# A change to a kernel

A Trainium2 kernel in raw Bass. Each change is traced through the code before it is run; then its result is given, and at the end why.

## The inputs

From the reference program:

~~~python
D_MODEL = 1024
BATCH = 1
SEQ = 512
DEPTH = 2
GRID_W = 64
CTX_LEN = 256
N_MIXERS = 2
NORM_EPS = 1e-6
MLA_HEADS = 8
QK_NOPE = 128
QK_ROPE = 64
V_DIM = 128
Q_LORA = 256
KV_LORA = 128
MLA_WIDTH = MLA_HEADS * V_DIM
MLA_IN_WIDTH = Q_LORA + KV_LORA + QK_ROPE + MLA_WIDTH
ROPE_AXIS_DIM = QK_ROPE // 2
ROPE_THETA = 10000.0
Q_BLOCK = 128
FOURIER_WIDTH = D_MODEL
FOURIER_GROUPS = 8
FOURIER_GROUP_DIM = FOURIER_WIDTH // FOURIER_GROUPS
N_MLA_LAYERS = (DEPTH + 1) // 2
N_FOURIER_LAYERS = DEPTH // 2
ADA_STD = 0.5 * D_MODEL ** -0.5
DEPTH_2 = 1
MOBA_HEADS = 8
MOBA_HEAD_DIM = 64
MOBA_BLOCK = 256
MOBA_TOPK = 3
MOBA_Q_CHUNK = 32
GLA_HEADS = 4
GLA_DK = D_MODEL // 2 // GLA_HEADS
GLA_DV = D_MODEL // GLA_HEADS
GLA_GATE_RANK = 16
GLA_GATE_TAU = 16.0
GLA_CHUNK = 64
T5_BUCKETS = 32
T5_MAX_DIST = 128
D_FF = 4 * D_MODEL
EPS = 1e-6
MOBA_WIDTH = MOBA_HEADS * MOBA_HEAD_DIM
GLA_K_WIDTH = GLA_HEADS * GLA_DK
GLA_V_WIDTH = GLA_HEADS * GLA_DV
D_IN = sum(IN_SPLIT_SIZES)
def setup_inputs(seed=0):
    out = dict(first_inputs(seed))
    for name, value in second_inputs(seed + 1).items():
        if name != "x":
            out[name + "_2"] = value
    return out
def setup_inputs(seed=0):
    import zlib
    import numpy as np
    out = dict(_drawn_inputs(seed))
    spreads = {}
    factors = {'ctx': 7.263,
     'norm_g': 8.0,
     'b_ada': 3.451,
     'mla_g_qa': 8.0,
     'mla_g_kva': 8.0,
     'moba_q_norm_g_2': 8.0,
     'moba_k_norm_g_2': 8.0,
     'gla_gate_bias_2': 4.037,
     'gla_out_norm_g_2': 3.493,
     't5_bias_2': 3.232}
    for name, (base, spread) in spreads.items():
        noise = np.random.default_rng([zlib.crc32(name.encode()), seed]).standard_normal(out[name].shape)
        drawn = base * np.exp(spread * noise) if base else spread * noise
        out[name] = jnp.asarray(drawn.astype(out[name].dtype))
    for name, factor in factors.items():
        out[name] = (out[name] * factor).astype(out[name].dtype)
    return out
~~~

## The kernel

This version passes the check below. Parts that the changes do not touch are left out, as marked.

~~~python
import math
from contextlib import ExitStack
import numpy as np
import concourse.bass as bass
from concourse import mybir
P = 128
T = 512
TC = 256
TK = T + TC
D = 1024
KC = D // P
TT = T // P
# ... lines 13 to 35 left out
A0, G1, HD, MO, FG, FZ, FO, MV, MK, MS, BM, GK, GG, BG, WO, FF = (
# ... lines 37 to 93 left out
def build(nc, d):
# ... lines 95 to 99 left out
    with ctx:
# ... lines 101 to 116 left out
        IDENT = at("ident", 152, [P, P])
# ... lines 118 to 120 left out
        ONES = at("ones", 153, [P, P])
# ... lines 122 to 128 left out
        RSC = at("row_rstd", 154.6875, [P, 8])
# ... lines 130 to 139 left out
        UCH = at("uc_hi", 88, [P, KC, TC], f32r)
        UCL = at("uc_lo", 96, [P, KC, TC], f32r)
        DIAG = at("rstd_diag", 168, [P, TT, P])
        AROW = [at(f"ada_row{n}", 164 - 2 * n, [2, T]) for n in range(2)]
        AROW += [at("ada_row2", 166, [4, T]), at("ada_row3", 204, [2, T])]
        XSQ = at("x_squares", 104, [P, KC, T])
        CSQ = at("ctx_squares", 104, [P, KC, TC])
# ... lines 147 to 153 left out
        CRSTD = at("ctx_rstd", 170, [P, TC])
        XSUM, CSUM = at("x_square_sum", 171, [P, T]), at("ctx_square_sum", 173, [P, TC])
        CTX = at("ctx_features", 174, [P, KC, TC])
# ... lines 157 to 191 left out
        def m_slot(q):
            return slice(P * (q * (q + 1) // 2), P * ((q + 1) * (q + 2) // 2))
# ... lines 194 to 200 left out
        def low_parts(m):
            return [(QLO[m], slice(0, T))] if m < MH - 1 else [(QLO7[0], slice(0, 3 * P)), (QLO7[1], slice(3 * P, T))]
        def low_block(m, q):
            return QLO[m][:, q * P:(q + 1) * P] if m < MH - 1 else QLO7[0][:, q * P:(q + 1) * P] if q < 3 else QLO7[1][:]
        HEAD_ROWS = (slice(0, MD), slice(MD, 2 * MD))
# ... lines 206 to 242 left out
        PB = ctx.enter_context(nc.psum_tensor("psum", [P, 8 * T], f32))
        def bank(b, n=T, o=0):
            return PB[:, b * T + o:b * T + o + n]
# ... lines 246 to 278 left out
        in_sum = sem("x_then_ctx_square_sum")
        q_hi1 = sem("second_quarter_hi")
        in_sq = sem("x_then_ctx_squares")
        f_add, ADDED0 = sem("ff_added"), 0
        q_lo1, mod_done = sem("second_quarter_lo_then_rstd_diag"), sem("mod0_done_then_down_hi")
        ada_row = sem("ada_rows_copied")
        u0_e, u0_hi, u0_lo = sem("u0_e"), sem("u0_hi"), sem("u0_lo")
        spread_mm = sem("bias_then_sums_and_rstd_spread")
        bias_row = sem("bias_row_done_then_down_lo_by_vector")
        bias_out = sem("bias_stored")
        link_s = sem("vector_steps")
# ... lines 290 to 295 left out
        kv_raw = [sem("kv_up_loaded0"), sem("kv_up_loaded1")]
# ... lines 297 to 301 left out
        norm = {k: sem(f"norm_{k}") for k in ("h", "sq", "acc", "ss", "sqrt", "rstd", "e", "hi", "lo")}
        HALVES = (slice(0, HALF), slice(HALF, T))
        N0 = 4 + 2 * 4
        def so_far(n, k):
            if n == 0:
                return 0
            first = {"acc": N0 + 2, "h": N0, "sq": N0, "ss": 2, "sqrt": 2, "rstd": 2}.get(k, 2 * KC)
            return first + {"acc": KC + 2, "ss": 1, "sqrt": 1, "rstd": 1}.get(k, KC) * (n - 1)
# ... lines 310 to 405 left out
        def unit_out(j, u):
            if u == TURNED:
                return PB[:, T:T + TK]
            if u == K_CTX:
                return bank(0 if j else 7, TC)
# ... lines 411 to 420 left out
        K_GAIN = slice(ROW["k_norm"], ROW["k_norm"] + 1)
# ... lines 422 to 430 left out
        def _(sp):
# ... lines 432 to 443 left out
            def load_tile(t0, i, j, src, k, per=4):
                if t0 or j >= 2:
                    sp.wait_ge(lo_done, tile_no(t0 - 1, i, j, per))
                sp.dma_start(RAW[:, j % 2, :].rearrange("p (k n) -> p k n", k=k), src.rearrange("(k p) n -> p k n", p=P))\
                    .then_inc(raw_full[j % 2], 16)
            def key_rope_tile():
                sp.wait_ge(lo_done, 2)
                cols = RAW[:, 1, :].rearrange("p (k n) -> p k n", k=KC)
                src = d["mla_w_in"][:, 3 * P:3 * P + ROPE].rearrange("(k p) n -> p k n", p=P)
                sp.dma_start(cols[:, :, 0:ROPE], src).then_inc(kv_raw[1], 16)
                sp.dma_start(cols[:, :, ROPE:P], src).then_inc(raw_full[1], 16)
            def load(t0, n, w, c0):
                if n == 1:
                    for j in range(4):
                        load_tile(t0, None, j, w[:, c0 + j * P:c0 + (j + 1) * P], KC)
                else:
                    with sp.Fori(0, n) as i:
                        for j in range(4):
                            load_tile(t0, i, j, w[:, bass.ds(4 * P * i + (c0 + j * P), P)], KC)
            def gate_tile(r):
                c0 = QL + KVL + ROPE + r * P
                load_tile(G1 + r - r % 4, None, r % 4, d["mla_w_in"][:, c0:c0 + P], KC)
            load_tile(A0, None, 0, d["mla_w_in"][:, 0:P], KC)
            load_tile(A0, None, 1, d["mla_w_in"][:, P:2 * P], KC)
            sp.dma_start(CTX[:], d["ctx"].rearrange("(k p) n -> p k n", p=P)).then_inc(s_ctx, 16)
            sp.dma_start(COS[:], d["rope_cos"]).then_inc(s_mask, 16)
            sp.dma_start(SIN[:], d["rope_sin"]).then_inc(s_mask, 16)
            sp.dma_start(HPICK[:], d["head_pick"]).then_inc(s_mask, 16)
            def gate_load(r):
                sp.dma_start(ada_source(r)[:], ada_weights(4 + r)).then_inc(s_adaw[r % 2], 16)
            load_tile(A0, None, 2, d["mla_w_in"][:, 2 * P:3 * P], KC)
# ... lines 475 to 483 stand in the diff
                .then_inc(bias_out, 16)
            gate_tile(2)
            gate_tile(3)
            sp.wait_ge(tile_done, 4)
            gate_load(2)
            gate_tile(4)
            sp.wait_ge(ada_used, 2)
            gate_load(3)
            for r in range(5, 8):
                gate_tile(r)
            def head_weights(h):
                sp.wait_ge(lo_done, HD + h - 1)
                slot = h % 2
                cols = RAW[:, slot, 0:512].rearrange("p (k n) -> p k n", k=2)
                up = d["mla_w_qup"][:, 192 * h:192 * (h + 1)].rearrange("(k p) n -> p k n", p=P)
                sp.dma_start(RAW[:, slot, 512:768], d["mla_w_kvup"][:, 256 * h:256 * (h + 1)]).then_inc(kv_raw[slot], 16)
                if h % 2 == 0:
                    pair = d["mla_w_qup"][:, 192 * h + 192 + NOPE:192 * h + 384].rearrange("(k p) n -> p k n", p=P)
                    sp.dma_start(cols[:, :, NOPE + ROPE:256], pair).then_inc(kv_raw[slot], 16)
                sp.dma_start(cols[:, :, 0:192], up).then_inc(raw_full[slot], 16)
            for h in range(HEADS):
                head_weights(h)
            def out_tile(j):
                load_tile(MO + j - j % 4, None, j % 4, d["mla_w_out"][:, j * P:(j + 1) * P], KC)
            for j in range(4):
                out_tile(j)
            sp.wait_ge(s_mm, 4 * HEADS)
            gate_load(4)
            out_tile(4)
            sp.wait_ge(un_mm, unit_mm_no(LAST, O_LAT))
# ... lines 514 to 582 left out
            def store(m, half, done):
                sp.wait_ge(f_add, ADDED0 + done)
                cols = slice(half * T, (half + 1) * T)
# ... lines 586 to 597 left out
        def _(pool):
# ... lines 599 to 601 left out
            def clear_sum(n):
                pool.memset(ACC[:, 0:T // 2], 0.0).then_inc(norm["acc"], 1)
                pool.memset(ACC[:, T // 2:T], 0.0).then_inc(norm["acc"], 1)
                pool.wait_ge(norm["acc"], so_far(n, "acc") + 2)
            def add_square(n, c, slot):
                pool.wait_ge(norm["sq"], so_far(n, "sq") + c + 1)
                pool.wait_ge(norm["acc"], so_far(n, "acc") + c + 2)
                pool.tensor_tensor(ACC[:], ACC[:], SQ[:, slot, :], ALU.add).then_inc(norm["acc"], 1)
            for j in range(4):
                split_lo(A0, None, j)
# ... lines 612 to 624 left out
            def add_half_square(n, cols):
                pool.wait_ge(norm["sq"], n + 1)
                pool.wait_ge(norm["acc"], n + 2)
                pool.tensor_tensor(ACC[:, cols], ACC[:, cols], SQ[:, n % 2, cols], ALU.add).then_inc(norm["acc"], 1)
# ... lines 629 to 700 left out
        def _(act):
            def split_hi(t0, i, j, per=4):
                act.wait_ge(raw_full[j % 2], raw_count(t0, i, j, per))
                act.activation(WH[:, j, :], RAW[:, j % 2, :], ACT.Copy).then_inc(hi_done, 1)
            act.dma_start(T5[:], d["t5_bias_2"]).then_inc(s_t5, 16)
            act.dma_start(HOT[0:BUCKETS, :], d["bucket_hot"]).then_inc(s_t5, 16)
            act.dma_start(HOT[BUCKETS:BUCKETS + 1, :], d["mask_row"][0:1, :]).then_inc(s_t5, 16)
            act.dma_start(IDENT[:], d["identity"]).then_inc(s_const, 16)
            act.wait_ge(ones_set, 2)
            act.activation(DUMMY[:, 0:1], EPST[:], ACT.Silu)
            act.wait_ge(s_cols, 16)
            for n in range(2):
                act.activation(CACT[:, :, n], COLS[:, 8 * n:8 * n + 8], ACT.Silu).then_inc(cact_done, 1)
            act.wait_ge(cact_done, 2)
            act.activation(CSPLIT[:, :, 0:2], CACT[:], ACT.Copy).then_inc(cact_done, 1)
            act.activation(DUMMY[:, 0:1], EPST[:], ACT.Sqrt)
            def x_squares(n):
                act.wait_ge(s_x[n // 2], 16)
                act.activation(XSQ[:, 2 * n:2 * n + 2, :], HT[:, 2 * n:2 * n + 2, :], ACT.Square).then_inc(in_sq, 1)
            def ada_row_copy(n, q, done):
                act.wait_ge(ada_mm, done)
                act.activation(AROW[n][:], ada_row_bank(q)[0:4 if q == 1 else 2, :], ACT.Copy).then_inc(ada_row, 1)
            def second_hi(n):
                act.activation(QHI[:, 2 * n:2 * n + 2, :], AQ[1][:, 2 * n:2 * n + 2, :], ACT.Copy).then_inc(q_hi1, 1)
            ada_row_copy(0, 0, 1)
            act.wait_ge(s_adaq[1], 16)
            second_hi(0)
            second_hi(1)
            ada_row_copy(1, 2, 2)
            second_hi(2)
            second_hi(3)
            x_squares(0)
            x_squares(1)
# ... lines 734 to 742 stand in the diff
            split_hi(A0, None, 0)
            for c in range(4):
                lat_hi(c)
                if c == 0:
                    split_hi(A0, None, 1)
            ada_row_copy(3, 3, 5)
            act.wait_ge(s_ctx, 16)
            act.wait_ge(in_sum, 1)
            for n in range(2):
                act.activation(CSQ[:, 4 * n:4 * n + 4, :], CTX[:, 4 * n:4 * n + 4, :], ACT.Square).then_inc(in_sq, 1)
# ... lines 753 to 762 stand in the diff
                act.activation(SQ[:, j, :], bank(j), ACT.Square).then_inc(a_sq, 1)
            for c in range(KC):
                act.wait_ge(u0_e, KC + c + 1)
                act.activation(UCH[:, c, :], E[:, c % 2, 0:TC], ACT.Identity, bias=ADAC[:, c:c + 1]).then_inc(u0_hi, 1)
            for j in range(4):
                if j >= 2:
                    act.wait_ge(tile_done, j + 1)
                if j == 2:
                    act.wait_ge(a_ss, 2)
                    act.activation(CK[:, 0:TC], bank(4, TC), ACT.Copy)
                    act.activation(SQ[:, 1, 0:TC], bank(4, TC), ACT.Square).then_inc(a_sq, 1)
                    act.activation(SQ[:, 0, :], bank(2), ACT.Square).then_inc(a_sq, 1)
                    act.activation(CK[:, TC:TK], bank(2), ACT.Copy).then_inc(a_raw, 1)
                elif j == 3:
                    act.activation(KP[:, 0:TC], bank(5, TC), ACT.Copy).then_inc(a_raw, 1)
                split_hi(G1, None, j)
                if j == 2:
                    act.activation(RQ[:], bank(6), ACT.Sqrt, scale=1.0 / QL, bias=EPST[:]).then_inc(a_sqrt, 1)
            act.wait_ge(a_ss, 4)
            act.activation(RKV[:, 0:TC], bank(4, TC, TC), ACT.Sqrt, scale=1.0 / KVL, bias=EPST[:])
            act.activation(RKV[:, TC:TK], bank(6), ACT.Sqrt, scale=1.0 / KVL, bias=EPST[:]).then_inc(a_sqrt, 1)
            def head_hi(h):
                act.wait_ge(kv_raw[h % 2], 16 * (h // 2 + 2) if h % 2 else 32 * (h // 2 + 1))
                act.wait_ge(raw_full[h % 2], raw_count(HD, None, h))
                act.activation(WH[:, h % 4, 0:768], RAW[:, h % 2, 0:768], ACT.Copy).then_inc(hi_done, 1)
            act.wait_ge(ada_used, 1)
            for r in range(7):
                act.wait_ge(tile_done, G1 + r + 1)
                act.activation(SG[:, r, :], bank(r % 4), ACT.Silu)
                if r < 4:
                    split_hi(G1 + 4, None, r)
# ... lines 794 to 805 left out
            def unit(j, u):
                par, out = j % 2, unit_out(j, u)
                if u == ROPED:
                    act.wait_ge(un_e, j // 2 + 1)
                    rows = slice(ROPE * par, ROPE * (par + 1))
# ... lines 811 to 817 left out
                elif u == K_LAT:
                    act.activation(KNH[par][:, TC:TK], out, ACT.Copy).then_inc(un_hi, 1)
                elif u == K_CTX:
                    act.activation(KNH[par][:, 0:TC], out, ACT.Copy).then_inc(un_hi, 1)
# ... lines 822 to 831 left out
            def turned(j, q):
                n = 4 * j + q
                for part, (k0, k1) in enumerate(TURN_PARTS):
                    act.wait_ge(t_mm, 2 * n + part + 1)
                    act.activation(PTH[:, k0:k1, q * P:(q + 1) * P], bank(2 + part, (k1 - k0) * P).rearrange("p (k n) -> p k n", n=P),
# ... lines 837 to 855 left out
            for j in range(HEADS):
# ... lines 857 to 884 left out
                elif j >= 5:
                    split_hi(MO, None, j - 5)
# ... lines 887 to 890 left out
            split_hi(MO, None, 3)
            act.activation(DUMMY[:, 0:1], EPST[:], ACT.Sqrt)
            def half_square(n, c, cols):
                act.wait_ge(norm["h"], n + 1)
                act.wait_ge(norm["acc"], n + 1)
# ... lines 896 to 906 left out
            for j in range(4):
                half_square(j, j, slice(0, T))
                split_hi(MO + 4, None, j)
# ... lines 910 to 913 left out
            split_hi(FG, None, 0)
            for j, chunks in ((1, (0, 1, 2)), (2, (3, 4, 5)), (3, (6, 7))):
# ... lines 916 to 918 left out
                split_hi(FG, None, j)
# ... lines 920 to 925 left out
            for j in range(4):
# ... lines 927 to 929 left out
                split_hi(FG + 4, None, j)
            for j in range(4):
                act.wait_ge(tile_done, FG + 4 + j + 1)
                act.activation(SG[:, 4 + j, :], bank(j), ACT.Silu)
                split_hi(FZ, None, j)
# ... lines 935 to 937 left out
            def z_folded(n):
                act.wait_ge(z_fold, 3 * (n + 1))
                act.activation(ZH[:, n % 2, :], ZF[:, n % 2, :], ACT.Copy).then_inc(z_hi, 1)
                split_hi(FZ + 4 + n - n % 4, None, n % 4)
# ... lines 942 to 956 left out
            with act.Fori(0, 2) as i:
                for j in range(4):
                    c = 4 * i + j
                    act.wait_ge(norm["h"], so_far(1, "h") + c + 1)
                    act.wait_ge(norm["acc"], so_far(1, "acc") + c + 1)
# ... lines 962 to 968 left out
                    split_hi(FO + 4, i, j)
            act.wait_ge(s2_mix, 1)
            act.activation(RT[:], WM[:], ACT.Sqrt, scale=1.0 / D, bias=DUMMY[:, 1:2]).then_inc(r1_sqrt, 1)
            def key_tile_hi(j):
                act.wait_ge(tile_done, MV + j + 1)
                split_hi(MK, None, j)
            def unit_hi(c):
                act.wait_ge(u0_e, 2 * KC + c + 1)
                act.activation(UH[:, c, :], E[:, c % 2, :], ACT.Copy).then_inc(u0_hi, 1)
            def next_tile_hi(n):
                act.wait_ge(tile_done, MS + n - 3)
                split_hi(MS + n - n % 4, None, n % 4)
# ... lines 981 to 1052 left out
            def output(m):
                rows = slice(MD * (m % 2), MD * (m % 2 + 1))
# ... lines 1055 to 1084 left out
            for j in range(4):
                act.wait_ge(tile_done, BM + j + 1)
                split_hi(GK, None, j)
# ... lines 1088 to 1098 left out
            with act.Fori(0, 2) as i:
                for j in range(4):
                    act.wait_ge(tile_done, tile_no(GK + 1, i, j, 12))
                    act.activation(GQK[:, j, :], bank(qk_bank(j)), ACT.Copy).then_inc(g_raw, 1)
                    if j < 2:
                        split_hi(GK + 4, i, j, 12)
# ... lines 1105 to 1122 left out
                def values(hh):
# ... lines 1124 to 1127 left out
                    for j in range(2 * hh, 2 * hh + 2):
                        split_hi(GK + 8, i, j, 12)
# ... lines 1130 to 1149 left out
                def out_gate(j):
                    act.wait_ge(tile_done, tile_no(GK + 9, i, j, 12))
                    act.activation(SG[:, 4 * i + j, :], bank(gate_out_bank(j)), ACT.Silu).then_inc(y_s, 1)
                    split_hi(GK + 12, i, j, 12)
# ... lines 1154 to 1163 left out
                split_hi(GK + 4, i, 2, 12)
                split_hi(GK + 4, i, 3, 12)
# ... lines 1166 to 1187 left out
            with act.Fori(0, 2) as i:
                for j in range(4):
                    act.wait_ge(tile_done, tile_no(GG + 1, i, j))
                    act.activation(GSIG[:, 4 * i + j, :], bank(4 + j), ACT.Sigmoid).then_inc(gg_s, 1)
                    split_hi(GG + 4, i, j)
            with act.Fori(0, 2) as i:
                for j in range(4):
                    c = 4 * i + j
                    act.wait_ge(tile_done, tile_no(BG + 1, i, j))
                    split_hi(BG + 4, i, j)
                    act.wait_ge(x_e, c + 1)
                    act.activation(UH[:, c, :], E[:, j % 2, :], ACT.Copy).then_inc(x_hi, 1)
            with act.Fori(0, 2) as i:
                for j in range(4):
                    c = 4 * i + j
                    act.wait_ge(norm["h"], so_far(2, "h") + c + 1)
                    act.wait_ge(norm["acc"], so_far(2, "acc") + c + 1)
# ... lines 1205 to 1207 left out
                    split_hi(WO + 4, i, j)
            act.wait_ge(c_ss, SS0 + 1)
            act.activation(RSC[:, 0:TT].unsqueeze(2), bank(2, 2 * TT).rearrange("p (m n) -> p m n", n=2)[:, :, 0:1], ACT.Sqrt,
# ... lines 1211 to 1220 left out
            def up_hi(n, j):
                if n < PHASES:
                    split_hi(FF + HID * n, None, j)
# ... lines 1224 to 1249 left out
                    hidden_hi(n, x)
                up_hi(n + 1, 3)
                if n < PHASES - 1:
                    squared(n + 1, 0)
                    up_hi(n + 2, 0)
                    for x in range(7):
                        down_hi(n + 1, x)
        @block.vector
        def _(v):
            steps = Steps(link_s)
            def step(ins):
                ins.then_inc(link_s, 1)
                steps.k += 1
            def link(ins):
                step(ins)
                v.wait_ge(link_s, steps.now())
            v.memset(ONES[:], 1.0).then_inc(ones_set, 1)
            v.memset(EPST[:], EPS).then_inc(ones_set, 1)
            v.memset(RSC[:], 0.0).then_inc(ones_set, 1)
            v.wait_ge(s_cols, 16)
            v.wait_ge(cact_done, 3)
            v.tensor_tensor(CSPLIT[:, :, 2:4], CACT[:], f(CSPLIT[:, :, 0:2]), ALU.subtract).then_inc(cact_done, 1)
            v.wait_ge(s_t5, 48)
            v.memset(T5R[BUCKETS:BUCKETS + 1, :], 1.0).then_inc(bias_row, 1)
            v.tensor_copy(T5R[0:BUCKETS, :].rearrange("b (h a) -> b h a", h=MH), T5[:].unsqueeze(2).to_broadcast([BUCKETS, MH, P // MH]))\
                .then_inc(bias_row, 1)
            v.wait_ge(s_const, 16)
            link(v.tensor_tensor(SEL4[:], IDENT[0:4, 0:2], IDENT[0:4, 2:4], ALU.add))
            v.wait_ge(spread_mm, 1)
            v.tensor_copy(BROW[:], PB[:, 0:TOEP]).then_inc(bias_row, 1)
            for n in range(4):
# ... lines 1281 to 1296 stand in the diff
                two = lambda ap: ap.rearrange("p (g c) -> p g c", c=KC)[:, :, chunks]
                part = bank(7, 32).rearrange("p (g c n) -> p g c n", g=2, n=2)[:, :, chunks, :]
                bias = two(COLS[:, b0:b0 + 16])
                v.tensor_tensor(two(ADAL[0][:, 0:16]), part[:, :, :, 0], bias, ALU.add)
                link(v.tensor_tensor(two(ADAC[:]), part[:, :, :, 1], bias, ALU.add))
                scales, weights = slice(KC + 4 * half, KC + 4 * half + 4), COLS[:, g0 + 4 * half:g0 + 4 * half + 4]
                v.scalar_tensor_tensor(MULL[0][:, chunks], ADAL[0][:, scales], 1.0, weights, ALU.add, ALU.mult)
                v.scalar_tensor_tensor(MULC[:, chunks], ADAC[:, scales], 1.0, weights, ALU.add, ALU.mult).then_inc(mod_done, 1)
                v.wait_ge(mod_done, half + 1)
            def lat_e(c):
                if c >= 3:
                    v.wait_ge(u0_lo, c - 2)
                elif c == 2:
                    v.wait_ge(ada_row, 3)
                v.scalar_tensor_tensor(u_stage(c), HT[:, c, :], MULL[0][:, c:c + 1], bank(3), ALU.mult, ALU.mult).then_inc(u0_e, 1)
# ... lines 1312 to 1322 stand in the diff
                    if c < 4 * half + 2:
                        lat_e(c + 2)
                    lat_lo(c)
            v.wait_ge(in_sq, 7)
            link(v.tensor_tensor(CSQ[:, 0:4, :], CSQ[:, 0:4, :], CSQ[:, 4:8, :], ALU.add))
            link(v.tensor_tensor(CSQ[:, 0:2, :], CSQ[:, 0:2, :], CSQ[:, 2:4, :], ALU.add))
            v.tensor_tensor(CSUM[:], CSQ[:, 0, :], CSQ[:, 1, :], ALU.add).then_inc(in_sum, 1)
            def ctx_e(c):
                if c >= 2:
                    v.wait_ge(u0_lo, KC + c - 1)
                v.scalar_tensor_tensor(E[:, c % 2, 0:TC], CTX[:, c, :], MULC[:, c:c + 1], CRSTD[:], ALU.mult, ALU.mult).then_inc(u0_e, 1)
            def ctx_lo(c):
# ... lines 1335 to 1342 stand in the diff
                        ctx_e(c + 1)
                    ctx_lo(c)
            swap = [16 + x for x in range(16)] + list(range(16))
            def rotate(out, src, tmp):
                v.tensor_tensor(out, src, COS[:], ALU.mult)
                link(v.stream_shuffle(tmp, src, swap))
                link(v.tensor_tensor(tmp, tmp, SIN[:], ALU.mult))
                return v.tensor_tensor(out, out, tmp, ALU.add)
            link(v.tensor_scalar(QGAIN[:], COLS[:, ROW["q_norm"]:ROW["q_norm"] + 1], MD ** -0.5, None, ALU.mult))
            link(v.tensor_scalar(COLS[:, ROW["g_qa"]:ROW["g_qa"] + 2], COLS[:, ROW["g_qa"]:ROW["g_qa"] + 2], MLA_SCALE, None, ALU.mult))
            def modulation(r, k0=0, k1=KC):
                if k0 == 0:
                    v.wait_ge(s_adaw[r % 2], 16 * (1 + r // 2 + 1))
                    if r == 3:
                        v.wait_ge(ada_mm, ADA0 + 1)
                    if r:
                        v.wait_ge(ada_used, r)
                acc, w = ada_sum(r), ada_source(r)
                part = acc if r >= 6 else bank(7 if r else 5)
                for k in range(k0, k1):
                    into = acc if k == KC - 1 else part
                    if k:
                        ins = v.scalar_tensor_tensor(into, w[:, k, :], CACT[:, k, 0:1], part, ALU.mult, ALU.add)
                    else:
                        ins = v.tensor_scalar(into, w[:, k, :], CACT[:, k, 0:1], None, ALU.mult)
                    if k < KC - 1:
# ... lines 1369 to 1376 stand in the diff
            rotate(KP[:, TC:TK], bank(3), E[:, 0, :]).then_inc(a_n, 1)
            gq, gk = ROW["g_qa"], ROW["g_kva"]
            v.wait_ge(a_sqrt, 1)
            link(v.reciprocal(RQ[:], RQ[:]))
            v.scalar_tensor_tensor(CQ[:, 0, :], CQ[:, 0, :], COLS[:, gq:gq + 1], RQ[:], ALU.mult, ALU.mult)
            v.scalar_tensor_tensor(CQ[:, 1, :], CQ[:, 1, :], COLS[:, gq + 1:gq + 2], RQ[:], ALU.mult, ALU.mult).then_inc(a_n, 1)
            modulation(2)
            v.wait_ge(a_sqrt, 2)
            link(v.reciprocal(RKV[:], RKV[:]))
            v.scalar_tensor_tensor(CK[:], CK[:], COLS[:, gk:gk + 1], RKV[:], ALU.mult, ALU.mult).then_inc(a_n, 1)
            modulation(3)
            for n, (lo, hi, src) in enumerate(((KPL, KPH, KP), (CQL, CQH, CQ), (CKL, CKH, CK))):
                v.wait_ge(a_hi, n + 1)
                v.tensor_tensor(lo[:], src[:], f(hi[:]), ALU.subtract).then_inc(a_lo, 1)
            def unit(j, u):
                par, out = j % 2, unit_out(j, u)
                v.wait_ge(un_hi, unit_no(j, u))
                if u == TURNED:
                    v.tensor_tensor(CTL[:], out.rearrange("p (k n) -> p k n", n=P), f(CTH[:]), ALU.subtract).then_inc(un_lo, 1)
                elif u == NOPED:
                    v.tensor_tensor(QNL[:, par, :], out, f(QNH[:, par, :]), ALU.subtract).then_inc(un_lo, 1)
                elif u == ROPED:
                    hi, lo = slice(ROPE * par, ROPE * (par + 1)), slice(ROPE * (1 - par), ROPE * (2 - par))
                    v.tensor_tensor(QPS[lo, par, :], QPF[hi, :], f(QPS[hi, par, :]), ALU.subtract).then_inc(un_lo, 1)
                elif u == K_LAT:
                    v.tensor_tensor(KNL[par][:, TC:TK], out, f(KNH[par][:, TC:TK]), ALU.subtract).then_inc(un_lo, 1)
                elif u == K_CTX:
                    v.tensor_tensor(KNL[par][:, 0:TC], out, f(KNH[par][:, 0:TC]), ALU.subtract).then_inc(un_lo, 1)
                else:
                    v.tensor_tensor(OLL[:], out, f(OLH[:]), ALU.subtract).then_inc(un_lo, 1)
            def inverse(j, q):
                n, par = 4 * j + q, q % 2
                v.wait_ge(s_exp, n + 1)
                if q < 3:
                    v.reciprocal(PSUM_[:, 2 + par:3 + par], PSUM_[:, par:par + 1]).then_inc(s_inv, 1)
                else:
                    link(v.reciprocal(PSUM_[:, 2 + par:3 + par], PSUM_[:, par:par + 1]))
                    v.tensor_scalar(PA[:, par, :], PA[:, par, :], PSUM_[:, 2 + par:3 + par], None, ALU.mult).then_inc(s_fourth, 1)
            def turned(j, q):
                n = 4 * j + q
                for part, (k0, k1) in enumerate(TURN_PARTS):
                    v.wait_ge(t_hi, 2 * n + part + 1)
                    v.tensor_tensor(PTL[:, k0:k1, q * P:(q + 1) * P], bank(2 + part, (k1 - k0) * P).rearrange("p (k n) -> p k n", n=P),
# ... lines 1420 to 1485 left out
            modulation(4, 0, 3)
            unit(LAST, O_LAT)
            modulation(4, 3, 7)
            output(LAST)
            output_lo(LAST)
            modulation(4, 7)
            def rstd(n):
                v.wait_ge(norm["sqrt"], so_far(n, "sqrt") + 1)
                v.reciprocal(RS[:], RS[:]).then_inc(norm["rstd"], 1)
# ... lines 1495 to 1497 left out
            def half_rstd(h):
                v.wait_ge(norm["sqrt"], h + 1)
                v.reciprocal(norm_rstd(h), RS[:, HALVES[h]]).then_inc(norm["rstd"], 1)
# ... lines 1501 to 1514 left out
            for c in range(4):
                v.wait_ge(tile_done, MO + c + 1)
                attention_added(c, bank(c), slice(0, T))
                if c < 2:
                    modulation(5, 4 * c, 4 * c + 4)
# ... lines 1520 to 1544 left out
            for r in range(6, 8):
                modulation(r)
# ... lines 1547 to 1608 left out
            v.reciprocal(RT[:], RT[:]).then_inc(w_rstd, 1)
# ... lines 1610 to 1614 left out
            for c in range(KC + 1):
# ... lines 1616 to 1619 left out
                if c >= 1:
                    m = c - 1
                    v.wait_ge(u0_hi, 2 * KC + c)
# ... lines 1623 to 1630 left out
            link(v.reciprocal(RS1[:], RS1[:]))
# ... lines 1632 to 1638 left out
            def key_normed(m):
                v.wait_ge(q_rt, m + 1)
                link(v.reciprocal(KS[:, m, :], KS[:, m, :]))
# ... lines 1642 to 1660 left out
            def query_rstd(p):
                v.wait_ge(q_rt, TT + p // 2 + 1)
                link(v.reciprocal(QR[:, p:p + 2, :, :], QR[:, p:p + 2, :, :]))
# ... lines 1664 to 1678 left out
            def scale(m, q):
                x, w = q, (q + 1) * P
                v.wait_ge(s_exp, M0 + 4 * m + q + 1)
                link(v.reciprocal(NMAX[:, x:x + 1], MSTAT[:, 4 + x:5 + x]))
                v.tensor_scalar(MP[:, m_slot(q)], MP[:, m_slot(q)], NMAX[:, x:x + 1], None, ALU.mult).then_inc(s_scaled, 1)
            def turned(m, q):
                v.wait_ge(t_hi, 2 * M0 + 4 * m + q + 1)
                s = slice(q * P, (q + 1) * P)
                v.tensor_tensor(MTL[:, 0:q + 1, s], bank(6 + q % 2, (q + 1) * P).rearrange("p (k n) -> p k n", n=P),
                                f(MTH[:, 0:q + 1, s]), ALU.subtract).then_inc(t_lo, 1)
            def output(m):
                rows = slice(MD * (m % 2), MD * (m % 2 + 1))
                v.wait_ge(o_hi, HEADS + m + 1)
                other = slice(MD * (1 - m % 2), MD * (2 - m % 2))
# ... lines 1693 to 1729 left out
            def low_lo():
                v.wait_ge(l_cp, 1)
                rows = slice(64, 64 + RANK)
# ... lines 1733 to 1754 left out
            with v.Fori(0, 2) as i:
# ... lines 1756 to 1779 left out
                def values_lo(hh):
                    vals = slice(hh * DV, (hh + 1) * DV)
                    for b in range(2):
                        v.wait_ge(gv_hi, 4 * i + (2 * hh + b + 1))
                        m = slice(2 * b, 2 * b + 2)
# ... lines 1785 to 1812 left out
                def rows_scaled():
                    v.wait_ge(go_rt, 2 * i + 1)
                    v.reciprocal(ORS[:], ORS[:]).then_inc(go_ri, 1)
# ... lines 1816 to 1911 left out
            def add(n, x, p, m, half):
# ... lines 1913 to 1918 left out
                cols = slice(half * T, (half + 1) * T)
                v.scalar_tensor_tensor(ROWS[:, m, cols], bank(ff_bank(x, p)), RSC[:, m:m + 1], ROWS[:, m, cols], ALU.mult, ALU.add)\
# ... lines 1921 to 1923 left out
            v.reciprocal(RSC[:, 0:TT], RSC[:, 0:TT]).then_inc(c_rstd, 1)
            v.wait_ge(c_rstd, RSTD0 + 2)
            v.tensor_tensor(RSC[:, 0:TT], RSC[:, 0:TT], RSC[:, 0:TT], ALU.mult).then_inc(c_rstd, 1)
# ... lines 1927 to 1982 left out
        def _(pe):
# ... lines 1984 to 2003 left out
            for _ in range(12):
                pe.matmul(bank(6, P), ONES[:], ONES[:], start=True, stop=True)
# ... lines 2006 to 2014 left out
            def turn_row(n, q):
                pe.wait_ge(ada_row, n + 1)
                for b in range(4):
# ... lines 2018 to 2020 left out
                    else:
                        mm = pe.transpose(out, row, IDENT[0:2, 0:2])
# ... lines 2023 to 2027 left out
            pe.matmul(bank(1, P), T5R[:], HOT[:, T:TOEP], start=True, stop=True).then_inc(spread_mm, 1)
# ... lines 2029 to 2037 left out
            for k in range(KC):
                pe.wait_ge(q_lo1, k // 2 + 1)
# ... lines 2040 to 2042 left out
            pe.wait_ge(in_sum, 1)
            pe.wait_ge(bias_row, 3)
            for m in range(TT):
                mm = pe.matmul(bank(0, 2, 2 * m), XSUM[:, m * P:(m + 1) * P], ONES[:, 0:2], start=True, stop=True)
            mm.then_inc(spread_mm, 1)
            ada(3, 4, 6)
            pe.wait_ge(q_lo1, 4 + TT)
            for m in range(TT):
                mm = pe.matmul(bank(3, P, m * P), ONES[:], DIAG[:, m, :], start=True, stop=True)
            mm.then_inc(spread_mm, 1)
            ada(3, 6, KC)
            def last_columns():
                turn_row(2, 1)
                turn_row(3, 3).then_inc(ada_mm, 1)
            def lat_step(j, k):
                return three(bank(j), wsl(WH, j, k), wsl(WL, j, k), UH[:, k, :], UL[:, k, :], k == 0, k == KC - 1)
            pe.wait_ge(lo_done, 1)
            pe.wait_ge(in_sq, 5)
            for k in range(4):
                pe.wait_ge(u0_lo, k + 1)
                lat_step(0, k)
                if k == 1:
                    pe.wait_ge(mod_done, 1)
                    last_columns()
            pe.wait_ge(lo_done, 2)
            for k in range(4):
                lat_step(1, k)
            for k in range(4, KC):
                pe.wait_ge(u0_lo, k + 1)
                for j in range(2):
                    mm = lat_step(j, k)
                    if k == KC - 1:
                        mm.then_inc(tile_done, 1)
# ... lines 2076 to 2086 stand in the diff
                    mm = three(bank(2 + j, TC), wsl(WH, j, k), wsl(WL, j, k), UCH[:, k, :], UCL[:, k, :], k == 0, k == KC - 1)
                mm.then_inc(tile_done, 1)
                if j == 2:
                    for n in range(2):
                        pe.wait_ge(a_sq, n + 1)
                        pe.matmul(bank(6), ONES[:], SQ[:, n, :], start=n == 0, stop=n == 1).then_inc(a_ss, 1)
            pe.wait_ge(a_sq, 3)
            pe.matmul(bank(4, TC, TC), ONES[:], SQ[:, 1, 0:TC], start=True, stop=True).then_inc(a_ss, 1)
            def lat_key_sums():
                pe.wait_ge(a_sq, 4)
                pe.wait_ge(a_sqrt, 1)
                pe.matmul(bank(6), ONES[:], SQ[:, 0, :], start=True, stop=True).then_inc(a_ss, 1)
            def modulation(r):
                pe.wait_ge(ada_used, r + 1)
                for b in range(4):
                    mm = pe.matmul(bank(5, 2, 2 * (4 * r + b)), ada_sum(r)[:, b * P:(b + 1) * P], ONES[:, 0:2], start=True, stop=True)
                mm.then_inc(ada_mm, 1)
            for r in range(7):
                if r < 2:
                    pe.wait_ge(a_raw, 4 if r else 2)
                if r == 3:
                    pe.wait_ge(a_n, 1)
                product(G1 + r, r % 4, UH, UL)
                if r == 0:
                    lat_key_sums()
                for x in {1: (0, 1), 3: (2,), 5: (3,)}.get(r, ()):
                    modulation(x)
            def unit(j, u):
                if u == TURNED:
                    pe.wait_ge(lo_done, HD + 3)
                    for k in range(TK // P):
                        mm = pe.transpose(unit_out(j, u)[:, k * P:(k + 1) * P], CK[:, k * P:(k + 1) * P], IDENT[:])
# ... lines 2119 to 2133 left out
                elif u == K_LAT:
                    mm = three(out, wk(WH), wk(WL), CKH[:, TC:TK], CKL[:, TC:TK], True, True)
                else:
                    mm = three(out, wk(WH), wk(WL), CKH[:, 0:TC], CKL[:, 0:TC], True, True)
                mm.then_inc(un_mm, 1)
            def scores(j, q):
# ... lines 2140 to 2144 left out
                s = slice(q * P, (q + 1) * P)
# ... lines 2146 to 2151 left out
            def turn(j, q):
# ... lines 2153 to 2156 left out
                for part, (k0, k1) in enumerate(TURN_PARTS):
                    pe.wait_ge(t_lo, 2 * n - 1 + part) if n else pe.wait_ge(un_lo, unit_no(0, TURNED))
                    for k in range(k0, k1):
                        mm = pe.transpose(bank(2, P, k * P), PA[:, q % 2, k * P:(k + 1) * P], IDENT[:])
                    mm.then_inc(t_mm, 1)
            def weigh(j, q0=0, q1=4):
# ... lines 2163 to 2165 left out
                s = slice(q0 * P, q1 * P)
# ... lines 2167 to 2170 left out
            def output(j):
                pe.wait_ge(un_lo, unit_no(j, O_LAT) if j >= LAST - 1 else unit_no(j + 2, K_LAT))
                s = slice(512 + P, 512 + 2 * P)
# ... lines 2174 to 2231 left out
            def half_sums(h):
                pe.wait_ge(norm["acc"], 2 + 4 + 4 * (h + 1))
                pe.matmul(bank(3, HALF), ONES[:], ACC[:, HALVES[h]], start=True, stop=True).then_inc(norm["ss"], 1)
# ... lines 2235 to 2241 left out
            for j in range(4):
                pe.wait_ge(lo_done, MO + 4 + j + 1)
                half_tile(0, j, j).then_inc(mo_half, 1)
                if j == 1:
                    modulation(4)
                    modulation(5)
# ... lines 2248 to 2253 left out
            def sums(n, b):
                pe.wait_ge(norm["acc"], so_far(n, "acc") + KC + 2)
                pe.matmul(bank(b), ONES[:], ACC[:], start=True, stop=True).then_inc(norm["ss"], 1)
# ... lines 2257 to 2268 left out
            for r in range(6, 8):
                modulation(r)
            pe.wait_ge(s_mask, 48)
            pe.wait_ge(df_lo, 2)
            def dims(n):
# ... lines 2274 to 2276 left out
                cos, sine = slice(0, GROUP), slice(GROUP, 2 * GROUP)
                for q, part, last in ((EVEN_COS, cos, True), (ODD_SIN, sine, True), (EVEN_SIN, sine, False), (EDGE, cos, True),
                                      (ODD_COS, cos, True)):
                    s = slice(q * P, (q + 1) * P)
                    out = bank(4 + n % 2, P, P * (EVEN_SIN if q == EDGE else q))
                    mm = three(out, ZH[:, n % 2, s], ZL[:, n % 2, s], CDH[:, part], CDL[:, part], q != EDGE, last)
                mm.then_inc(d_mm, 1)
            def toks(n):
# ... lines 2285 to 2287 left out
                for odd, mats in ((0, (EVEN_COS, EVEN_SIN)), (1, (ODD_SIN, ODD_COS))):
                    for q in mats:
                        s = slice(q * P, (q + 1) * P)
# ... lines 2291 to 2318 left out
            def rows_tile(t, j, b, ready=None):
                pe.wait_ge(lo_done, t + j + 1)
                for k in range(2):
                    if ready is not None:
                        pe.wait_ge(ready, so_far(1, "lo") + 2 * j + k + 1)
                    n = slice(k * T, (k + 1) * T)
                    for m in range(TT):
                        s = slice(m * P, (m + 1) * P)
# ... lines 2327 to 2331 left out
            pe.wait_ge(norm["acc"], so_far(1, "acc") + KC + 2)
            pe.wait_ge(s2_acc, KC + 1)
            for a, acc in enumerate((ACC, ACC2)):
                for m in range(TT):
                    mm = pe.matmul(bank(0, 2, 2 * (4 * a + m)), acc[:, m * P:(m + 1) * P], ONES[:, 0:2], start=True, stop=True)
            mm.then_inc(s2_ss, 1)
            sums(1, 1)
            pe.matmul(bank(2), ONES[:], ACC2[:], start=True, stop=True).then_inc(s2_ss, 1)
# ... lines 2340 to 2363 left out
            for p in range(4):
                for m in range(TT):
                    mm = pe.transpose(bank(p, P, m * P), KT[:, m, p * P:(p + 1) * P], IDENT[:])
# ... lines 2367 to 2369 left out
            def scores(m, q0, q1):
# ... lines 2371 to 2377 left out
                for q in range(q0, q1):
                    if m or q >= 2:
                        pe.wait_ge(s_max, M0 + 4 * m + q - 1)
                    w, s = (q + 1) * P, slice(q * P, (q + 1) * P)
                    pe.matmul(bank(4 + q % 2, w), QTW[m][:, s], keys[:, m // 2, 0:w], start=True, stop=False)
                for q in range(q0, q1):
                    w, s = (q + 1) * P, slice(q * P, (q + 1) * P)
                    pe.matmul(bank(4 + q % 2, w), low_block(m, q), keys[:, m // 2, 0:w], start=False, stop=True).then_inc(s_mm, 1)
            def turn(m, q):
# ... lines 2387 to 2394 left out
                for k in range(q + 1):
                    mm = pe.transpose(bank(6 + q % 2, P, k * P), MP[:, m_slot(q)][:, k * P:(k + 1) * P], IDENT[:])
                mm.then_inc(t_mm, 1)
            def output(m):
                pe.wait_ge(t_lo, 2 * M0 + 4 * m + 4)
                half = 2 * (m % 2)
                for k in range(TT):
                    out = bank(m % 2, T - k * P, k * P)
                    pair = VPAIR[:, k, m // 2, half:half + 2, :].rearrange("p a d -> p (a d)")
# ... lines 2404 to 2441 left out
            def branch_half(j, o, k0, k1):
                for k in range(k0, k1):
                    s = slice(2 * P * k + P * o, 2 * P * k + P * (o + 1))
# ... lines 2445 to 2477 left out
            for i in range(2):
                def attention(hh):
# ... lines 2480 to 2483 left out
                    for k in range(TT):
                        mm = pe.transpose(bank(1 + 2 * hh, P, k * P), KST[hh][:, k, 1:3, :].rearrange("p a c -> p (a c)"), IDENT[:])
                    mm.then_inc(kd_t, 1)
                    pe.wait_ge(g_lo, 6 * i + 3 * hh + 3)
                    for k in range(TT):
                        s = slice(k * P, (k + 1) * P)
# ... lines 2490 to 2494 left out
                def kv(hh):
# ... lines 2496 to 2500 left out
                    vals = slice(hh * DV, (hh + 1) * DV)
# ... lines 2502 to 2504 left out
                def inside(hh):
                    pe.wait_ge(am_lo, 2 * i + hh + 1)
                    vals = slice(hh * DV, (hh + 1) * DV)
                    for k in range(TT):
                        s = slice(k * P, (k + 1) * P)
# ... lines 2510 to 2517 left out
                def turn_rows(hh):
                    pe.wait_ge(go_rt if hh == 0 else go_ri, 2 * i + 2)
                    for x in range(2):
                        for k in range(TT):
                            mm = pe.transpose(bank(2 * hh + x, P, k * P), OROW[hh][:, k, x * P:(x + 1) * P], IDENT[:])
# ... lines 2523 to 2540 left out
                for hh in range(2):
                    pe.wait_ge(lo_done, tile_no(GK + 6 + 2 * hh, i, 0, 12))
                    for m in range(TT):
                        if m == 3 and not hh:
                            pe.wait_ge(on_done, 4 * i + 3)
                        s, tiles = slice(m * P, (m + 1) * P), slice(2 * hh, 2 * hh + 2)
# ... lines 2547 to 2587 left out
            def turn_residual(g):
                if g >= 4:
                    pe.wait_ge(r_copied, COPIED0 + g - 3)
                m, half = g // 2, g % 2
                for c in range(4):
                    mm = pe.transpose(bank(4 + g % 4, P, c * P), HT[:, 4 * half + c, m * P:(m + 1) * P], IDENT[:])
                mm.then_inc(out_t, 1)
            def down(n, x, p):
# ... lines 2596 to 2610 left out
                for k in range(2):
                    s = slice(p * P, (p + 1) * P)
# ... lines 2613 to 2617 left out
            pe.wait_ge(norm["acc"], so_far(2, "acc") + KC + 2)
            for m in range(TT):
                mm = pe.matmul(bank(2, 2, 2 * m), ACC[:, m * P:(m + 1) * P], ONES[:, 0:2], start=True, stop=True)
# ... lines 2621 to 2672 left out
~~~

## The check

Each version is built for the chip and then run in the instruction-level simulator with its race detector on. The run must end, and the outputs must be finite and agree with the reference within bounds. A version can fail by a data race, a semaphore race, a deadlock, NaN or inf, wrong values, a read of memory that it has not written, or a refusal by the build. The simulator fills memory that was never written with NaN and refuses most reads of bytes that still belong to an earlier tile. The race detector takes semaphore waits and drains, with what follows from them, as order. Queue order serves between TensorE's matmuls and transposes, except in the row-tile case below; on another engine it does not order a compute instruction's write after an earlier compute instruction's read, whatever the distance. It also counts as data races, when nothing orders them, two engines on one PSUM bank and 32-partition quadrant, reads included; two matmuls from different row tiles of one tiling mode into one bank and quadrant; and two Pool instructions in which different Q7 cores both read or both write the same 16 partitions, the cores being counted from each operand's start partition. A wait on an engine's compute instruction covers its earlier compute instructions. Most reads of SBUF or PSUM bytes last written under another tensor's name are refused, padding included.

## Change 1, to the kernel above

~~~diff
--- before.py
+++ after.py
@@ -475,9 +475,9 @@
             sp.wait_ge(ada_mm, 4)
             gate_load(0)
             key_rope_tile()
+            gate_tile(0)
             sp.wait_ge(in_sum, 2)
             gate_load(1)
-            gate_tile(0)
             gate_tile(1)
             sp.wait_ge(bias_row, 3)
             sp.dma_start(toep.ap().rearrange("h (a b) t -> (h a) b t", b=MH), BROW[:].unsqueeze(1).to_broadcast([P, MH, TOEP]))\
@@ -734,9 +734,9 @@
             def lat_hi(c):
                 act.wait_ge(u0_e, c + 1)
                 act.activation(UH[:, c, :], u_stage(c), ACT.Identity, bias=ADAL[0][:, c:c + 1]).then_inc(u0_hi, 1)
-            ada_row_copy(2, 1, 4)
             x_squares(2)
             x_squares(3)
+            ada_row_copy(2, 1, 4)
             act.wait_ge(spread_mm, 2)
             act.activation(RSC[:, 0:TT], bank(0, 2 * TT).rearrange("p (m n) -> p m n", n=2)[:, :, 0], ACT.Sqrt, scale=1.0 / D, bias=EPST[:])\
                 .then_inc(in_sq, 1)
@@ -753,10 +753,10 @@
             for c in range(4, KC):
                 lat_hi(c)
             split_hi(A0, None, 2)
+            act.wait_ge(kv_raw[1], 16)
+            split_hi(A0, None, 3)
             act.wait_ge(spread_mm, 4)
             act.activation(CRSTD[:], bank(6, TC), ACT.Sqrt, scale=1.0 / D, bias=EPST[:]).then_inc(in_sq, 1)
-            act.wait_ge(kv_raw[1], 16)
-            split_hi(A0, None, 3)
             for j in range(2):
                 act.wait_ge(tile_done, j + 1)
                 act.activation(CQ[:, j, :], bank(j), ACT.Copy).then_inc(a_raw, 1)
@@ -1281,16 +1281,10 @@
                 v.wait_ge(q_hi1, n + 1)
                 k = slice(2 * n, 2 * n + 2)
                 v.tensor_tensor(QLOW[:, k, :], AQ[1][:, k, :], f(QHI[:, k, :]), ALU.subtract).then_inc(q_lo1, 1)
-            for n in range(2):
-                v.wait_ge(in_sq, 2 * n + 2)
-                a, b = slice(4 * n, 4 * n + 2), slice(4 * n + 2, 4 * n + 4)
-                link(v.tensor_tensor(XSQ[:, a, :], XSQ[:, a, :], XSQ[:, b, :], ALU.add))
-            link(v.tensor_tensor(XSQ[:, 0:2, :], XSQ[:, 0:2, :], XSQ[:, 4:6, :], ALU.add))
+            for n in range(1, 4):
+                v.wait_ge(in_sq, n + 1)
+                link(v.tensor_tensor(XSQ[:, 0:2, :], XSQ[:, 0:2, :], XSQ[:, 2 * n:2 * n + 2, :], ALU.add))
             v.tensor_tensor(XSUM[:], XSQ[:, 0, :], XSQ[:, 1, :], ALU.add).then_inc(in_sum, 1)
-            v.wait_ge(in_sq, 5)
-            link(v.reciprocal(RSC[:, 0:TT], RSC[:, 0:TT]))
-            for m in range(TT):
-                v.tensor_scalar(DIAG[:, m, :], IDENT[:], RSC[:, m:m + 1], None, ALU.mult).then_inc(q_lo1, 1)
             b0, g0 = ROW["b_ada"], ROW["norm_g"]
             def first_modulation(half):
                 chunks = slice(4 * half, 4 * half + 4)
@@ -1312,11 +1306,17 @@
             def lat_lo(c):
                 v.wait_ge(u0_hi, c + 1)
                 v.scalar_tensor_tensor(UL[:, c, :], u_stage(c), ADAL[0][:, c:c + 1], f(UH[:, c, :]), ALU.add, ALU.subtract).then_inc(u0_lo, 1)
+            def row_roots():
+                v.wait_ge(in_sq, 5)
+                link(v.reciprocal(RSC[:, 0:TT], RSC[:, 0:TT]))
+                for m in range(TT):
+                    v.tensor_scalar(DIAG[:, m, :], IDENT[:], RSC[:, m:m + 1], None, ALU.mult).then_inc(q_lo1, 1)
             for half in range(2):
                 v.wait_ge(ada_mm, ADA0 if half else 3)
+                first_modulation(half)
                 if half == 0:
+                    row_roots()
                     v.wait_ge(spread_mm, 3)
-                first_modulation(half)
                 lat_e(4 * half)
                 lat_e(4 * half + 1)
                 for c in range(4 * half, 4 * half + 4):
@@ -1335,8 +1335,6 @@
                 v.wait_ge(u0_hi, KC + c + 1)
                 v.scalar_tensor_tensor(UCL[:, c, :], E[:, c % 2, 0:TC], ADAC[:, c:c + 1], f(UCH[:, c, :]), ALU.add, ALU.subtract).then_inc(u0_lo, 1)
             def ctx_chunks():
-                v.wait_ge(in_sq, 8)
-                link(v.reciprocal(CRSTD[:], CRSTD[:]))
                 ctx_e(0)
                 for c in range(KC):
                     if c < KC - 1:
@@ -1369,8 +1367,11 @@
                         link(ins)
                     else:
                         ins.then_inc(ada_used, 1)
-            modulation(0)
+            modulation(0, 0, 3)
+            v.wait_ge(in_sq, 8)
+            link(v.reciprocal(CRSTD[:], CRSTD[:]))
             ctx_chunks()
+            modulation(0, 3)
             modulation(1)
             v.wait_ge(s_mask, 48)
             v.wait_ge(tile_done, 4)
@@ -2076,11 +2077,11 @@
             for j in range(2, 4):
                 pe.wait_ge(lo_done, j + 1)
                 for k in range(KC):
+                    if j == 2 and k == 5:
+                        pe.wait_ge(in_sum, 2)
+                        pe.wait_ge(u0_hi, KC)
+                        pe.matmul(bank(6, TC), ONES[:], CSUM[:], start=True, stop=True).then_inc(spread_mm, 1)
                     mm = lat_step(j, k)
-                if j == 2:
-                    pe.wait_ge(in_sum, 2)
-                    pe.wait_ge(u0_hi, KC)
-                    pe.matmul(bank(6, TC), ONES[:], CSUM[:], start=True, stop=True).then_inc(spread_mm, 1)
             for j in range(2, 4):
                 for k in range(KC):
                     pe.wait_ge(u0_lo, KC + k + 1)
~~~

### Trace

1. The hunks in order.
 - SP: `gate_tile(0)` (RAW slot 0, `raw_full[0]`, `lo_done`) moves above `wait_ge(in_sum, 2)` and `gate_load(1)`.
 - ScalarE: `ada_row_copy(2, 1, 4)` moves after `x_squares(3)` (`ada_mm`, `ada_row`, `in_sq`).
 - ScalarE: tile 3's `split_hi`, with its `kv_raw[1]` wait, moves before the `CRSTD` root (`spread_mm` 4, bank 6).
 - VectorE: the tree over `XSQ` becomes a three-step chain, and the `RSC`/`DIAG` block leaves this place.
 - VectorE: `row_roots()` now follows `first_modulation(0)`, which itself moves ahead of `spread_mm` 3 (bank 7, `q_lo1`, `mod_done`).
 - VectorE: the `CRSTD` reciprocal leaves `ctx_chunks`.
 - VectorE: `modulation(0)` is cut in two around `ctx_chunks()`: `modulation(0, 0, 3)`, the reciprocal, the chunks, `modulation(0, 3)`.
 - TensorE: the `CSUM` product (bank 6, `spread_mm`) moves to before `lat_step(2, 5)`.

2. SP. `load_tile` with j = 0 waits `lo_done` for a count that frees RAW slot 0, last used by tile 2. The helper `tile_no` is left out; by its pattern (G1 - 1 + 0) the count is 3. Could `lo_done` 3 hang on `gate_load(1)`? Tile 2's high part is issued by ScalarE after `lat_hi(7)`. That needs `u0_e` 8 from VectorE, which comes before any `modulation` call. No cycle appears. `gate_load(1)` still follows `in_sum` 2, so its source guard is kept.

3. ScalarE, the first move. The increments of `in_sq` stay in one order on one engine: four squares give 1 to 4, the `RSC` root gives 5, the ctx squares 6 and 7, `CRSTD` 8. Row copy 2 still precedes the `RSC` root, so `in_sq` 5 still implies `ada_mm` 4. Every wait keeps its meaning.

4. VectorE sum. n = 1 waits `in_sq` 2 and adds slots 2:4 into 0:2. n = 2 waits 3 and adds 4:6. n = 3 waits 4 and adds 6:8. Each is a `link`, so the next read waits on `link_s`. `XSUM` is slot 0 plus slot 1, the same eight squares. `CSQ` shares address 104, but ScalarE waits `in_sum` 1 before writing it. This closes.

5. `first_modulation(0)` earlier. It reads bank 7 after `ada_mm` 3. Can TensorE still be writing bank 7? Rows 2 and 3 are turned in `last_columns`, after `mod_done` 1. The quarter product that brings `ada_mm` to 4 fills rows of T = 512 fp32, a whole bank. In bank 7 it would have overwritten the turned columns that the passing version read after it, so it lies elsewhere. The `ada(3, ...)` product already ran beside this read, in its `ada(3, 6, KC)` part. No conflict follows.

6. `row_roots` after it. TensorE waits `q_lo1` 4 + 4 = 8 before the `DIAG` products. VectorE now needs `ada_mm` 3 first. Is that blocked by TensorE standing at `q_lo1` 8? The passing version needed `in_sq` 5 for `q_lo1` 8, and ScalarE raised it only after `ada_mm` 4, so `ada_mm` 4 is already issued before that TensorE wait. `spread_mm` 3 is waited on after `row_roots`, as it must be. There is no deadlock.

7. TensorE `CSUM`. At j = 2, k = 5 it waits `in_sum` 2 and `u0_hi` 8. VectorE raises `in_sum` 2 after `lat_lo(7)` and `in_sq` 7, neither needing tile 2's product. Bank 6 differs from `lat_step(2, k)`'s bank 2, so the open group in bank 2 keeps its bits. ScalarE's tile 3 split needs the key tile, whose SP waits are `ada_mm` 4 and `lo_done` 2; neither needs `spread_mm` 4. This closes too.

8. The split of `modulation(0)`. The code has `part = acc if r >= 6 else bank(7 if r else 5)`, so r = 0 uses bank 5. k = 0, 1, 2 write the partial into bank 5. Then `ctx_chunks()` runs for eight chunks. Then k = 3 to 6 read and write bank 5, and k = 7 reads bank 5 into `ada_sum(0)`. The partial must live in bank 5 throughout `ctx_chunks`. Who else uses bank 5 then?

9. TensorE's ctx loop is `three(bank(2 + j, TC), ...)`. For j = 2 this is bank 4; for j = 3 it is bank 5, columns 0:256, all partitions. Its waits are `u0_lo` KC + k + 1, that is 9 to 16, raised by `ctx_lo(0)` to `ctx_lo(7)`. At j = 2, k = 7 it passes 16. The sums between the two passes wait `a_sq` 1 and 2, which ScalarE raises from banks 0 and 1 before its ctx chunks. At j = 3 all eight `u0_lo` waits are already met. `lo_done` 4 was met earlier.

10. Does anything make TensorE wait for `modulation(0, 3)`? Its end raises `ada_used` 1, but TensorE first waits on that in its own `modulation(0)`, inside the later r = 1 trip. `ctx_lo(7)` raises `u0_lo` 16 and VectorE then starts k = 3. A wait on `u0_lo` 16 covers k = 0 to 2 only. In the previous order all eight steps stood before `ctx_e(0)`, so `u0_lo` 9 covered them. That cover is gone.

11. Consequence: VectorE's k = 3 to 7 accesses to bank 5 and TensorE's j = 3 writes to bank 5 are unordered, on the same bank and all four quadrants. The Trainium skill's PSUM page says that two engines on one bank and quadrant collide, and that the guard must be a semaphore per bank × quadrant. The TensorE group with its start flag would also replace the partial sum in columns 0:256, and VectorE's writes could spoil the `KP` ctx product.

12. Weighing. Steps 2 to 7 close without a hang or an uninitialised read. Step 9's overlap stands on every schedule, since no semaphore orders the pair. Wrong values would follow from it, but the race detector meets it first. The forecast is a data race on PSUM bank 5.

Verdict before the run: it fails with a data race (chance of passing: 3 in 100).

### Result

The version failed with a data race.

~~~text
PsumBankConflict: PSUM bank conflict (core 0): PE WRITE(psum) and the earlier DVE WRITE(psum) both use PSUM bank 5, partitions 0-31, and nothing orders them: the earlier instruction is DVE instruction #71 and engine PE is only synchronized with DVE instructions through #70.
Prior Instruction I-3818 : DVE TensorScalarPtr out=[dt.float32@psum_set+2560:[[4096, 128], [1, 512]]] in=[dt.float32@ada_w0_96_set+1536:[[4096, 128], [1, 512]], dt.float32@c_act_74_set+6:[[16, 128], [1, 1]], dt.float32@psum_set+2560:[[4096, 128], [1, 512]]] op0=AluOpType.mult reverse0=False op1=AluOpType.add reverse1=False apply_transpose=False is_tensor_scalar_addr=False is_scalar_tensor_tensor=True is_tensor_tensor_scan=False negate_second_output=False  update:S[vector_steps]++1
Current Instruction I-6806 :  PE Matmult wait:S[u0_lo]>=9 out=[dt.float32@psum_set+2560:[[4096, 128], [1, 256]]] in=[dt.float32r@uc_hi_87_set:[[2048, 128], [1, 256]], dt.float32r@w_hi_53_set+3072:[[4096, 128], [1, 128]]] start_tensor_calc=True stop_tensor_calc=False tile_size=(128, 128) tile_position=(0, 0) 
~~~

## Trying a fix

Step 11 found it: DVE #71 (`ada_w0` + 1536) is k = 3, PE's matmul (`w_hi` + 3072) is j = 3, k = 0, both in bank 5. Keeping r = 0's partial in `ada_sum(0)` preserves the split; `gate_load(2)` also lost the cover that `tile_done` 4 gave.

~~~diff
--- before.py
+++ after.py
@@ -486,4 +486,5 @@
             gate_tile(3)
             sp.wait_ge(tile_done, 4)
+            sp.wait_ge(ada_used, 1)
             gate_load(2)
             gate_tile(4)
@@ -1357,5 +1358,5 @@
                         v.wait_ge(ada_used, r)
                 acc, w = ada_sum(r), ada_source(r)
-                part = acc if r >= 6 else bank(7 if r else 5)
+                part = bank(7) if 0 < r < 6 else acc
                 for k in range(k0, k1):
                     into = acc if k == KC - 1 else part
~~~

VectorE no longer touches bank 5 here. `acc` is written from k = 0 under the same waits that covered k = 7 before, and r >= 6 already accumulates in place. SP's new wait needs only VectorE's `modulation(0, 3)`, which needs nothing from `gate_load(2)`, so no cycle. The remaining risk is left-out placement: later reads of `ada_source(0)` might meet a tensor written after the ctx chunks. Chance of passing: 83 in 100.

The patched version passed the check.

The pass confirms that moving the partial to `ada_sum(0)`, with the added wait, closes the fault and keeps the split; it was not run on a chip. The changed `part` line is the cure of the reported race. The wait on `ada_used` 1 rests on the left-out `ada_source` and was not tested alone. If `ada_source(2)` reuses the bytes of `ada_source(0)`, as `s_adaw[r % 2]` and the wait on `ada_used` 2 before `gate_load(3)` suggest, the wait is needed, because after the change `tile_done` 4 covers only k = 0 to 2 of `modulation(0)`. If it does not, the wait orders more than is needed.

## Why change 1 failed

The deciding rule, in the message and the Trainium skill's PSUM page, is one engine at a time per bank × quadrant, with a semaphore to order them. Before the change the whole `modulation(0)` stood before `ctx_e(0)`, so the first `u0_lo` wait covered every step of it. By that page a chip is exposed too: overlapping accesses raise a collision and spoil data, and a matmul with the start flag that lands before k = 7 has read the partial overwrites its columns 0:256.

The trace in hindsight. Steps 8 to 11 decided it. Step 12 has a false sentence: "Step 9's overlap stands on every schedule". What is certain is the missing order; whether the accesses overlap in time depends on the schedule, since VectorE could finish k = 7 before the matmul starts. Step 3's "Every wait keeps its meaning" is too wide: `in_sq` 3 and 4, and so `in_sum` 1, no longer cover row copy 2. No step followed `gate_load(2)`, whose wait on `tile_done` 4 no longer covers the later reads of `ada_source(0)`. Step 2 rested on the left-out `tile_no`, and step 5 on inference about the left-out `ada_row_bank`. The patched version keeps every hunk of the change and differs in two printed places only, so its pass, in the simulator, settles the doubts of steps 2 to 7 for the check. The message names only the bank 5 race, so the run does not show whether `gate_load(2)` was a second one.

To carry over. When a run of accesses to a PSUM bank is split around work whose semaphore releases another engine, check whether that engine's later reads or writes touch the same bank and quadrants, and whether the waits it makes still order them against the later part.
